# A change to a kernel

A Trainium2 kernel in Tile. Each change is traced through the code before it is run; then its result is given, and at the end why.

## The inputs

From the reference program:

~~~python
D_MODEL = 2048
BATCH = 1
SEQ = 512
DEPTH = 1
HEAD_DIM = 64
A_Q_HEADS = 12
A_KV_HEADS = 4
A_GROUP = A_Q_HEADS // A_KV_HEADS
WINDOW = 128
BLOCK = 128
B_HEADS = 12
C_HEADS = 4
C_HEAD_DIM = 128
MEM_TOKENS = 256
N_BRANCHES = 3
A_WIDTH = A_Q_HEADS * HEAD_DIM
A_KV_WIDTH = A_KV_HEADS * HEAD_DIM
B_WIDTH = B_HEADS * HEAD_DIM
C_WIDTH = C_HEADS * C_HEAD_DIM
EPS = 1e-6
NEG = -1e30
IN_SIZES = (A_WIDTH, A_KV_WIDTH, A_KV_WIDTH, A_WIDTH,
            B_WIDTH, B_WIDTH, B_WIDTH, B_WIDTH, B_HEADS,
            C_WIDTH, C_WIDTH,
            N_BRANCHES * D_MODEL)
IN_WIDTH = sum(IN_SIZES)
IN_OFFSETS = tuple(int(o) for o in np.cumsum(IN_SIZES)[:-1])
kernel_name = "hybrid_swa_fox_memory_gated_block"
_drawn_inputs = setup_inputs
def setup_inputs(seed: int = 0) -> dict:
    key = jax.random.key(seed)
    ks = jax.random.split(key, 20)
    f32 = jnp.float32
    nrm = lambda k, shape: jax.random.normal(k, shape, f32)
    return {
        "x": nrm(ks[0], (BATCH, SEQ, D_MODEL)),
        "mem": nrm(ks[1], (BATCH, MEM_TOKENS, D_MODEL)),
        "norm_gain": 1.0 + 0.02 * nrm(ks[2], (DEPTH, D_MODEL)),
        "mem_norm_gain": 1.0 + 0.02 * nrm(ks[3], (DEPTH, D_MODEL)),
        "w_in": nrm(ks[4], (DEPTH, D_MODEL, IN_WIDTH)) * D_MODEL ** -0.5,
        "b_forget": 3.0 + 0.5 * nrm(ks[5], (DEPTH, B_HEADS)),
        "q_gain_a": 1.0 + 0.02 * nrm(ks[6], (DEPTH, HEAD_DIM)),
        "k_gain_a": 1.0 + 0.02 * nrm(ks[7], (DEPTH, HEAD_DIM)),
        "sinks_a": 0.5 * nrm(ks[8], (DEPTH, A_Q_HEADS)),
        "q_gain_b": 1.0 + 0.02 * nrm(ks[9], (DEPTH, HEAD_DIM)),
        "k_gain_b": 1.0 + 0.02 * nrm(ks[10], (DEPTH, HEAD_DIM)),
        "q_gain_c": 1.0 + 0.02 * nrm(ks[11], (DEPTH, C_HEAD_DIM)),
        "k_gain_c": 1.0 + 0.02 * nrm(ks[12], (DEPTH, C_HEAD_DIM)),
        "w_mem_kv": nrm(ks[13], (DEPTH, D_MODEL, 2 * C_WIDTH)) * D_MODEL ** -0.5,
        "w_branch_a": nrm(ks[14], (DEPTH, A_WIDTH, D_MODEL)) * A_WIDTH ** -0.5,
        "w_branch_b": nrm(ks[15], (DEPTH, B_WIDTH, D_MODEL)) * B_WIDTH ** -0.5,
        "w_branch_c": nrm(ks[16], (DEPTH, C_WIDTH, D_MODEL)) * C_WIDTH ** -0.5,
        "w_out": nrm(ks[17], (DEPTH, D_MODEL, D_MODEL)) * D_MODEL ** -0.5,
    }
def setup_inputs(seed=0):
    import zlib
    import numpy as np
    out = dict(_drawn_inputs(seed))
    spreads = {}
    factors = {'norm_gain': 8.0,
     'mem_norm_gain': 8.0,
     'b_forget': 2.972,
     'q_gain_a': 8.0,
     'k_gain_a': 8.0,
     'sinks_a': 200.0,
     'q_gain_b': 8.0,
     'k_gain_b': 8.0,
     'q_gain_c': 8.0,
     'k_gain_c': 8.0}
    for name, (base, spread) in spreads.items():
        noise = np.random.default_rng([zlib.crc32(name.encode()), seed]).standard_normal(out[name].shape)
        drawn = base * np.exp(spread * noise) if base else spread * noise
        out[name] = __import__('jax').numpy.asarray(drawn.astype(out[name].dtype))
    for name, factor in factors.items():
        out[name] = (out[name] * factor).astype(out[name].dtype)
    return out
~~~

## The kernel

This version passes the check below. Parts that the changes do not touch are left out, as marked.

~~~python
import heapq
import itertools
from contextlib import ExitStack
import numpy as np
import concourse.bass as bass
import concourse.tile as tile
from concourse import mybir
from concourse._compat import with_exitstack
from concourse.masks import make_identity
F32 = mybir.dt.float32
F32R = mybir.dt.float32r
AF = mybir.ActivationFunctionType
# ... lines 13 to 15 left out
P = 128
D = 2048
S = 512
M = 256
KT = D // P
NT = S // P
# ... lines 22 to 24 left out
QB, KB, VB, ZB, FB = 2048, 2816, 3584, 4352, 5120
QC, ZC, GATE = 5132, 5644, 6156
UK = 2
BOFF = (0, 512, 1024, 896)
BASES_B = ((15, 24, 35.5, 46, 54, 70.5), (15, 24, 34.5, 47, 58, 71.5))
BASES_A = (12, 19, 23.5, 37.5, 43, 48.5, 52, 69.5, 73.5, 78.5, 83, 89)
BASES_C = (12, 22, 38, 48)
STEPS_B = (-11, -8, -4, -2, 0, 1, 1.5, 2.5, 3, 5, 12, 12.5, 14, 15.5)
STEPS_A = (-6, -5, 0, -1.5, 6.5, 8, 11)
STEPS_C = (-7, -5, 0.5, 1, 6.5, 8, 11)
@with_exitstack
def tile_hybrid_block(ctx, tc, xT, x, memT, mem, ng, mng, w_in, b_forget, gqa, gka, sinks, gqb, gkb, gqc, gkc,
                      w_mem, w_a, w_b, w_c, w_out, relm, out):
# ... lines 38 to 44 stand in the diff
    cp.tile([P, 96], F32, name="lead")
    ident = cp.tile([P, P], F32, name="ident")
# ... lines 47 to 54 stand in the diff
    mngt = cp.tile([P, KT], F32, name="mngt")
    ac.dma_start(out=ngt, in_=ng)
    gains = {}
    mhalf = cp.tile([P, 8], F32, name="mhalf")
    po.memset(mhalf, -0.5)
    ac.activation(relt[:, :8], mhalf, AF.Exp)
    def late_constants():
        sy.dma_start(out=mngt, in_=mng)
        sy.dma_start(out=bfor, in_=b_forget.partition_broadcast(P))
        sy.dma_start(out=nsink, in_=sinks.partition_broadcast(P))
        later(20, lambda: po.tensor_scalar(nsink, nsink, -1.0, None, op0=ALU.mult))
        sy.dma_start(out=relt, in_=relm)
        for name, g, d in (("qa", gqa, 64), ("ka", gka, 64), ("qb", gqb, 64), ("kb", gkb, 64), ("qc", gqc, 128), ("kc", gkc, 128)):
            t = cp.tile([P, 1], F32, name=f"g_{name}")
            for o in range(0, P, d):
                sy.dma_start(out=t[o:o + d, :], in_=g)
            if name[0] == "q":
                t2 = cp.tile([P, 1], F32, name=f"gs_{name}")
                later(20, lambda t=t, t2=t2, d=d: ve.tensor_scalar(t2, t, float(np.float32(d) ** np.float32(-0.5)), None,
                                                                   op0=ALU.mult))
                t = t2
            gains[name] = t
    nsink = cp.tile([P, 12], F32, name="nsink")
    bfor = cp.tile([P, 12], F32, name="bfor")
    rstds = cp.tile([P, 16], F32, name="rstds")
# ... lines 80 to 85 stand in the diff
    def at_slot(t, f):
        heapq.heappush(agenda, (t, next(seq), f))
    def later(dt, f):
        at_slot(clock[0] + dt, f)
    def tick():
        clock[0] += 0.5
        while agenda and agenda[0][0] <= clock[0]:
            heapq.heappop(agenda)[2]()
        for c in list(chains):
            c.advance()
    def flush():
        assert not chains
        while agenda:
            heapq.heappop(agenda)[2]()
    chains = []
    free = {"T": 2, "P": 2, "PT": 1, "Q": 3, "KH": 3, "KL": 2, "bias": 2, "cb": 2}
# ... lines 102 to 104 left out
    class Chain:
        def __init__(self, base, steps):
            self.base = base
            self.steps = list(steps)
            chains.append(self)
        def advance(self):
            while self.steps and self.base + self.steps[0][0] <= clock[0]:
                o, takes, f = self.steps[0]
                if any(free[n] < takes.count(n) for n in takes):
                    self.base = clock[0] + 0.5 - o
# ... lines 115 to 121 left out
    def weights(r0, segs, rows):
        cnt[0] += 1
        if not rows and cnt[0] % 2:
            raw = at.p.tile([P, 2, 512], F32, tag="cb", bufs=2, name=f"raw{cnt[0]}")
        else:
            raw = wp.tile([P, 2, 512], F32, tag="raw", name=f"raw{cnt[0]}")
        n = 0
        for w, c0, cn in segs:
            if rows:
                src = w[r0:r0 + 2 * P, c0:c0 + cn].rearrange("(k p) n -> p k n", p=P)
            else:
                src = w[r0:r0 + P, c0:c0 + 2 * cn].rearrange("p (k n) -> p k n", n=cn)
            sy.dma_start(out=raw[:, :, n:n + cn], in_=src)
            n += cn
        res = []
        for i in range(2):
            hi = wp.tile([P, 512], F32R, tag="whi", bufs=4, name=f"whi{cnt[0]}_{i}")
            lo = wp.tile([P, 512], F32R, tag="wlo", bufs=4, name=f"wlo{cnt[0]}_{i}")
            ac.copy(hi[:, :n], raw[:, i, :n])
            def low(i=i, hi=hi, lo=lo):
                ve.tensor_sub(lo[:, :n], raw[:, i, :n], f32(hi[:, :n]))
# ... lines 143 to 148 left out
    def psum_pj(name):
        return ps.tile([P, 512], F32, tag="pj", bufs=4, name=name)
    class Stream:
        def __init__(self):
            self.units = []
            self.next_load = 0
            self.loaded = {}
        def add(self, name, segs, kind, act, nkt, evac, pre=None):
            banks = {}
            nu = nkt if kind == "mem" else nkt // UK
            for u in range(nu):
                self.units.append((name, segs, kind, act, evac, pre, u, nu, banks))
        def load(self, i):
            while self.next_load <= min(i, len(self.units) - 1):
                j = self.next_load
                name, segs, kind, act, evac, pre, u, nu, banks = self.units[j]
                if pre is not None and kind != "mem":
                    pre(u)
                if j == 0:
                    self.loaded[j] = first_unit(segs)
                elif kind == "mem":
                    self.loaded[j] = weights(u * P, segs, False)
                    pre(u)
                else:
                    self.loaded[j] = weights(u * UK * P, segs, True)
                self.next_load += 1
        def run(self, i):
            self.load(i + 1)
            name, segs, kind, act, evac, pre, u, nu, banks = self.units[i]
            ws = self.loaded.pop(i)
            xh, xl = act(u)
            last = u == nu - 1
            if kind == "mem":
                work = [(2 * c + t, c, 0, t) for c in range(2) for t in range(2)]
            elif last:
                work = [(b, k, k, b) for b in range(4) for k in range(UK)]
            else:
                work = [(b, k, k, b) for k in range(UK) for b in range(4)]
            todo = {}
            for b, w, k, t in work:
                todo[b] = todo.get(b, 0) + 3
                if u == 0 and b not in banks:
                    banks[b] = psum_pj(f"{name}_{b}")
            fresh = set(banks) if u == 0 else set()
            seqs = []
            for b, w, k, t in work:
                hi, lo, n = ws[w]
                c = slice(t * P, (t + 1) * P)
                if kind == "chan":
                    pb = banks[b]
                    ops = [(hi[:, c], xh[:, k, :]), (hi[:, c], xl[:, k, :]), (lo[:, c], xh[:, k, :])]
                else:
                    pb = banks[b][:, :n]
                    ops = [(xh[:, k, c], hi[:, :n]), (xh[:, k, c], lo[:, :n]), (xl[:, k, c], hi[:, :n])]
                seqs.append([(b, pb, a, m) for a, m in ops])
            if i == 0:
                seqs = [[q[o] for q in seqs[4 * k:4 * k + 4]] for k in range(UK) for o in range(3)]
            done = 0
            for ops in seqs:
                for b, pb, a, m in ops:
                    todo[b] -= 1
                    pe.matmul(pb, a, m, start=b in fresh, stop=last and not todo[b])
                    fresh.discard(b)
                    done += 1
                    if last and not todo[b]:
                        evac(b, banks[b])
                    if done % 3 == 0:
                        tick()
    st = Stream()
    def act_x(u):
        return ah[u], al[u]
    tok = tc.tile_pool(name="tok", bufs=1)
# ... lines 221 to 229 left out
    def first_unit(segs):
        (w, c0, n), = segs
        raw = wp.tile([P, 2, 512], F32, tag="raw", name="raw0")
# ... lines 233 to 237 left out
        for k in range(UK):
            hi = wp.tile([P, 512], F32R, tag="whi", bufs=4, name=f"whi0_{k}")
            lo = wp.tile([P, 512], F32R, tag="wlo", bufs=4, name=f"wlo0_{k}")
            low = x_part(0, t, k)
# ... lines 242 to 251 left out
        sy.dma_start(out=t, in_=xT[u * UK * P:(u + 1) * UK * P, :].rearrange("(k p) n -> p k n", p=P))
# ... lines 253 to 279 left out
    def mem_norm(t0):
        ss = earlyp.tile([P, 2, 2], F32, name="ss_m")
        def load(t, c):
            r = earlyp.tile([P, 1024], F32, tag="xtok", bufs=2, name=f"xt{t}{c}")
            sy.dma_start(out=r, in_=mem[t * P:(t + 1) * P, c * 1024:(c + 1) * 1024])
            later(10, lambda: ac.activation(r, r, AF.Square, accum_out=ss[:, t, c:c + 1]))
        def finish():
            v = earlyp.tile([P, 2], F32, name="v_m")
            ve.tensor_tensor(v, ss[:, :, 0], ss[:, :, 1], op=ALU.add)
            ve.tensor_scalar(v, v, 1.0 / D, EPS, op0=ALU.mult, op1=ALU.add)
            power(mrstd, v, 2)
# ... lines 291 to 316 left out
    def evac_qk(key, tag, n, hd, bufs, scale=rstd, nt=NT, after=None, wait=0.5):
        nh = n // hd
        state = {}
        def f(b, pb, c0=0):
            if after is not None:
                after(b, pb)
            if b == 0:
                state["t"] = tokp.tile([P, nt, n], F32, tag=tag, bufs=bufs, name=f"t_{key}")
            t = state["t"]
            if scale is None:
                ac.copy(t[:, b, :], pb[:, c0:c0 + n])
            else:
                ac.activation(t[:, b, :], pb[:, c0:c0 + n], AF.Copy, scale=scale[:, b:b + 1])
            normalise(t[:, b, :], nh, hd, f"{key}{b}", wait, b if scale is None else None)
            if b == nt - 1:
                toks[key] = t
        return f
    def evac_v(key, nh):
        state = {}
        def f(b, pb, c0=0):
            if b == 0:
                state["v"] = tokp.tile([P, NT, nh, P], F32R, tag="V", bufs=1, name=f"V_{key}")
            v = state["v"]
            n = nh * 64
            src = pb[:, c0:c0 + n].rearrange("p (h d) -> p h d", d=64)
            ac.activation(v[:, b, :, 0:64], src, AF.Copy, scale=rstd[:, b:b + 1])
            ve.scalar_tensor_tensor(out=v[:, b, :, 64:128], in0=src, scalar=rstd[:, b:b + 1],
                                    in1=f32(v[:, b, :, 0:64]), op0=ALU.mult, op1=ALU.subtract)
            if b == NT - 1:
                toks[key] = v
# ... lines 347 to 349 left out
        ve.scalar_tensor_tensor(out=fl[:, b, :], in0=pb[:, 384:396], scalar=rstd[:, b:b + 1], in1=bfor,
                                op0=ALU.mult, op1=ALU.add)
# ... lines 352 to 375 left out
    def forget_rows(lfv):
# ... lines 377 to 381 left out
        rows = earlyp.tile([12, S], F32, name="f_rows")
# ... lines 383 to 386 left out
        ve.tensor_tensor_scan(cr, rows, zero, 0.0, op0=ALU.add, op1=ALU.add)
        sy.dma_start(out=cdram, in_=cr)
# ... lines 389 to 398 left out
    at = Attn()
    def tbank(name):
        return ps.tile([P, 512], F32, tag="T", bufs=2, name=name)
    def sbank(name):
        return ps.tile([P, 512], F32, tag="S", bufs=2, name=name)
    def avbank(name):
        return ps.tile([P, 512], F32, tag="T", bufs=2, name=name)
# ... lines 406 to 427 left out
    def split(dst_hi, dst_lo, src):
        ac.copy(dst_hi, src)
        def low():
            ve.tensor_tensor(dst_lo, src, f32(dst_hi), op=ALU.subtract)
            release("T")
        later(0.5, low)
    def pv_out(av, dst, half, name):
        def copy():
            tmp = tokp.tile([P, 512], F32, tag="sc", bufs=2, name=name)
            ac.copy(tmp[0:64, :], av[64:128, :])
            later(1, lambda: add(tmp))
        def add(tmp):
            ve.tensor_tensor(dst, av[0:64, :], tmp[0:64, :], op=ALU.add)
            release("T")
# ... lines 442 to 449 left out
    def head_B(h, kv):
        s = {}
        def s1(i):
# ... lines 453 to 459 left out
            bi = s["b", i]
# ... lines 461 to 469 left out
        def sb(i):
            n = (i + 1) * P
            bi = at.p.tile([P, S], F32, tag="bias", bufs=2, name=f"biB{h}_{i}")
# ... lines 473 to 476 left out
        def s2(g):
            p = s["p"]
            if g == 0:
                s["hi"] = at.p.tile([P, 1280], F32R, tag="PH", bufs=1, name=f"phB{h}")
                s["lo"] = at.p.tile([P, 1280], F32R, tag="PL", bufs=1, name=f"plB{h}")
# ... lines 482 to 490 left out
        def s3():
            q, kh, kl, v, hv, cb = kv()
            av = avbank(f"avB{h}")
# ... lines 494 to 499 left out
        def done():
            release("Q", "KH", "KL", *(["cb"] if h % 2 else []))
# ... lines 502 to 509 left out
    def head_A(h, kv):
        s = {}
        def s1(pr):
            q, kh, kl, v, hv = kv()
            if pr == 0:
                bi = s["bi"] = at.p.tile([P, S], F32, tag="bias", bufs=2, name=f"biA{h}")
                po.tensor_scalar(bi[:, :256], relt, -float(slopes[h]), None, op0=ALU.mult)
                p = at.p.tile([P, 1280], F32, tag="P", bufs=2, name=f"pA{h}")
# ... lines 518 to 520 left out
            bi, den, pv = s["bi"], s["den"], s["p"]
# ... lines 522 to 533 left out
        def s2(g):
            pv = s["p"]
            if g == 0:
                s["hi"] = at.p.tile([P, 1280], F32R, tag="PH", bufs=1, name=f"phA{h}")
                s["lo"] = at.p.tile([P, 1280], F32R, tag="PL", bufs=1, name=f"plA{h}")
# ... lines 539 to 547 left out
            split(s["hi"][:, o:o + c], s["lo"][:, o:o + c], tb[:, :c])
        def s3():
            q, kh, kl, v, hv = kv()
            av = avbank(f"avA{h}")
            for j in (0, 2, 1, 3):
                n = 256 if j < 3 else 128
                for w, t in enumerate((s["hi"], s["lo"])):
                    pe.matmul(av[:, j * P:j * P + n], v[:, j, hv, :], t[:, j * 256:j * 256 + n],
                              start=(j == 0 and w == 0), stop=(j == 3 and w == 1))
            pv_out(av, ys["A"][(h % 2) * 64:(h % 2) * 64 + 64, h // 2, :], h % 2, f"avsA{h}")
        def done():
            release("Q", "bias", *(["KH", "KL"] if h % 3 == 2 else []))
        o = STEPS_A
        return [(o[2], ["P", "bias"], lambda: s1(0)), (o[3], [], lambda: (s1(1), done())), (o[4], ["T", "PT"], lambda: s2(0)),
                (o[5], ["T"], lambda: (s2(1), release("P"))), (o[6], ["T"], lambda: (s3(), release("PT")))]
    def head_C(h, kv):
        s = {}
        def s1(pr):
            qh, ql, kh, kl, vh, vl = kv()
            if pr == 0:
                p = at.p.tile([P, 1280], F32, tag="P", bufs=2, name=f"pC{h}")
                s["den"] = cp.tile([P, 16], F32, tag="den", bufs=2, name=f"denC{h}")
                s["p"] = p[:, :1024].rearrange("p (i k) -> p i k", k=M)
            pv, den = s["p"], s["den"]
            sb = sbank(f"sC{h}_{pr}").rearrange("p (i k) -> p i k", k=M)
            for i in (2 * pr, 2 * pr + 1):
                qs = slice(i * P, (i + 1) * P)
# ... lines 575 to 580 left out
            for i in (2 * pr, 2 * pr + 1):
                later(0.5, lambda i=i: ac.activation(pv[:, i, :], sb[:, i % 2, :], AF.Exp, bias=nm[:, i % 2:i % 2 + 1],
                                                     scale=1.0, accum_out=den[:, i:i + 1]))
                later(2, lambda i=i: scaled(pv[:, i, :], den, i))
        def s2(j):
            pv = s["p"]
            if j == 0:
                s["hi"] = at.p.tile([P, 1280], F32R, tag="PH", bufs=1, name=f"phC{h}")
                s["lo"] = at.p.tile([P, 1280], F32R, tag="PL", bufs=1, name=f"plC{h}")
            tb = tbank(f"ptC{h}_{j}")
            for i in range(NT):
                pe.transpose(tb[:, i * P:(i + 1) * P], pv[:, i, j * P:(j + 1) * P], ident)
            split(s["hi"][:, j * S:(j + 1) * S], s["lo"][:, j * S:(j + 1) * S], tb)
        def s3():
            qh, ql, kh, kl, vh, vl = kv()
            av = avbank(f"avC{h}")
            c = slice(h * P, (h + 1) * P)
            n = 0
            for j in range(2):
                ph, pl = s["hi"][:, j * S:(j + 1) * S], s["lo"][:, j * S:(j + 1) * S]
                for a, m in ((vh[:, j, c], ph), (vh[:, j, c], pl), (vl[:, j, c], ph)):
                    pe.matmul(av, a, m, start=(n == 0), stop=(n == 5))
# ... lines 603 to 609 stand in the diff
        def done():
            release("Q", "Q", "KH", "KH")
        o = STEPS_C
        return [(o[2], ["P"], lambda: s1(0)), (o[3], [], lambda: (s1(1), done())), (o[4], ["T", "PT"], lambda: s2(0)),
                (o[5], ["T"], lambda: (s2(1), release("P"))), (o[6], ["T"], lambda: (s3(), release("PT")))]
    def plan(bases, heads):
        t0 = clock[0]
        for base, steps in zip(bases, heads, strict=True):
            Chain(t0 + base, steps)
    def heads_B(part):
        cache = {}
        def prep(pr, which):
            if which == "q":
                cb = at.p.tile([P, 2, S], F32, tag="cb", bufs=2, name=f"cb{part}{pr}")
                for e in range(2):
                    h = part * 6 + 2 * pr + e
                    sy.dma_start(out=cb[:, e, :], in_=cdram[h:h + 1, :].partition_broadcast(P))
                cache[pr, "c"] = cb
            src = toks[f"{which}B{part}"]
            tb = heads_T(src, pr * P, NT, f"t{which}B{part}{pr}")
            f, g = (q_stack, "qb") if which == "q" else (k_stack, "kb")
            cache[pr, which] = [f(tb, e, gains[g], f"{which}B{part}{pr}{e}") for e in range(2)]
            later(1, lambda: release("T"))
        def mk(hl):
# ... lines 634 to 636 left out
            pre = [(STEPS_B[0], ["T", "Q", "Q", "cb"], lambda: prep(hl // 2, "q")),
                   (STEPS_B[1], ["T", "KH", "KH", "KL", "KL"], lambda: prep(hl // 2, "k"))] if hl % 2 == 0 else []
            return pre + head_B(part * 6 + hl, kv)
        return [mk(hl) for hl in range(6)]
    def heads_A():
        qc_, kc_ = {}, {}
        def prep_q(h):
# ... lines 644 to 646 left out
            later(1, lambda: release("T"))
        def prep_k(g):
            tk = heads_T(toks["kA"], (g // 2) * P, NT, f"tkA{g}")
            kc_[g] = k_stack(tk, g % 2, gains["ka"], f"kA{g}")
            later(1, lambda: release("T"))
        def mk(h):
# ... lines 653 to 655 left out
            pre = [(STEPS_A[0], ["T", "Q", "Q"], lambda: prep_q(h))] if h % 2 == 0 else []
            pre += [(STEPS_A[1], ["T", "KH", "KL"], lambda: prep_k(h // 3))] if h % 3 == 0 else []
            return pre + head_A(h, kv)
        return [mk(h) for h in range(12)]
    def heads_C():
        cache = {}
        def prep_q(h):
# ... lines 663 to 665 left out
            ac.activation(qh, tq, AF.Copy, scale=gains["qc"])
# ... lines 667 to 703 left out
    st.add("kvA", [(w_in, KA, 512)], "tok", act_x, KT, two(evac_qk("kA", "tk", 256, 64, 1), evac_v("vA", 4), 256))
    n_p3 = len(st.units)
    mact = {}
    def load_m(k0):
        if k0 == 0:
            mem_acts(0)
        if k0 % 2 == 1 and k0 + 1 < KT:
            mem_acts((k0 + 1) // 2)
    def mem_acts(u):
        t = tokp.tile([P, 512], F32, tag="sc", bufs=2, name=f"mraw{u}")
        tv = t.rearrange("p (k n) -> p k n", k=UK)
        sy.dma_start(out=tv, in_=memT[u * UK * P:(u + 1) * UK * P, :].rearrange("(k p) n -> p k n", p=P))
        h = at.p.tile([P, S], F32R, tag="KH", bufs=3, name=f"mh{u}").rearrange("p (k n) -> p k n", k=UK)
        l = at.p.tile([P, S], F32R, tag="Q", bufs=3, name=f"ml{u}").rearrange("p (k n) -> p k n", k=UK)
        mact[u] = (h, l)
        def part(k):
            g = mngt[:, u * UK + k:u * UK + k + 1]
            ac.activation(h[:, k, :], tv[:, k, :], AF.Copy, scale=g)
            later(0.5, lambda: ve.scalar_tensor_tensor(out=l[:, k, :], in0=tv[:, k, :], scalar=g, in1=f32(h[:, k, :]),
                                                       op0=ALU.mult, op1=ALU.subtract))
        for k in range(UK):
# ... lines 725 to 730 left out
    def evac_m(b, pb):
        if b < 2:
            ev_mk(b, pb)
# ... lines 734 to 738 left out
        ac.activation(v[:, 0, t, :], pb, AF.Copy, scale=mrstd[:, t:t + 1])
        ve.scalar_tensor_tensor(out=v[:, 1, t, :], in0=pb, scalar=mrstd[:, t:t + 1], in1=f32(v[:, 0, t, :]),
                                op0=ALU.mult, op1=ALU.subtract)
# ... lines 742 to 744 left out
    zorder = (("B", 0), ("B", 2), ("B", 4), ("C", 0), ("A", 0), ("A", 2), ("A", 4), ("C", 2))
    zcol = {"A": ZA, "B": ZB, "C": ZC}
    ahead = {("C", 0)}
    def evac_z(c):
        state, fin, mul = {}, [], []
        def f(b, pb):
            br, i = zorder[2 * c + b // 2]
            e = b % 2
            y = ys[br][:, i:i + 2, :]
            if e == 0:
                state[b] = at.p.tile([P, 2, S], F32, tag="cb", bufs=2, name=f"z{br}{i}")
            z = state[b - e]
            pre = (br, i) in ahead
            ve.tensor_tensor(y[:, e, :] if pre else z[:, e, :], pb, rstdb, op=ALU.mult)
            if e == 0:
                return
# ... lines 761 to 767 stand in the diff
                later(5, mul[1])
        return f
    def add_z(c):
        segs = [(w_in, zcol[br] + i * P, 2 * P) for br, i in zorder[2 * c:2 * c + 2]]
        st.add(f"z{c}", segs, "chan", act_x, KT, evac_z(c))
    add_z(0)
    add_z(1)
    st.add("qC", [(w_in, QC, 512)], "tok", act_x, KT, two(ev_c[0], ev_c[1], 256))
    n_p4 = len(st.units)
    st.add("mem", [(w_mem, 0, 512)], "mem", lambda u: tuple(a[:, u % UK:u % UK + 1, :] for a in mact[u // UK]), KT,
           evac_m, load_m)
    n_pm = len(st.units)
# ... lines 780 to 867 stand in the diff
    manual = tc.manual_schedule(engines={mybir.EngineType.PE, mybir.EngineType.DVE, mybir.EngineType.Activation, mybir.EngineType.Pool})
    manual.__enter__()
    wz = earlyp.tile([P, S], F32R, name="wz")
    ve.memset(rstdb, 0.0)
    ve.tensor_copy(wz, rstdb)
    wb = tbank("warm_up")
    for _ in range(5):
        pe.matmul(wb, wz[:, :P], wz, start=True, stop=True)
    st.load(1)
    at_slot(20, late_constants)
    at_slot(36.5, x_norm)
    run(0, 8)
    mem_norm(clock[0] + 4)
    later(20, x_rows)
    run(8, n_p1)
    early.__exit__(None, None, None)
    atp = tc.tile_pool(name="at", bufs=1)
    at.p = atp.__enter__()
    for e in range(2):
        kt = at.p.tile([P, S], F32R, name=f"kl{e}", tag=f"kl{e}")
        po.memset(f32(kt[64:128, :]), 0.0)
        klt.append(kt)
    plan(BASES_B[0], heads_B(0))
    run(n_p1, n_p2)
    plan(BASES_B[1], heads_B(1))
    run(n_p2, n_p3)
    plan(BASES_A, heads_A())
    run(n_p3, n_pm)
    plan(BASES_C, heads_C())
    run(n_pm, n_p5)
# ... lines 898 to 906 stand in the diff
          "w_mem", "w_a", "w_b", "w_c", "w_out", "relm"]
def kernel(**inputs):
    import concourse.bacc as bacc
    from concourse.bass_utils import run_bass_kernel_spmd
    def layer(n):
        return np.asarray(inputs[n])[0]
    xi, mi = layer("x"), layer("mem")
    rel = np.arange(P)[:, None] + P - np.arange(2 * P)[None, :]
    relm = np.where((rel >= 0) & (rel < P), rel, 1e33).astype(np.float32)
    vals = {
        "xT": xi.T, "x": xi, "memT": mi.T, "mem": mi,
        "ng": layer("norm_gain").reshape(KT, P).T, "mng": layer("mem_norm_gain").reshape(KT, P).T,
        "w_in": layer("w_in"), "b_forget": layer("b_forget").reshape(1, 12), "sinks": layer("sinks_a").reshape(1, 12),
# ... lines 920 to 922 left out
        "w_mem": layer("w_mem_kv"), "w_a": layer("w_branch_a"), "w_b": layer("w_branch_b"), "w_c": layer("w_branch_c"),
        "w_out": layer("w_out"), "relm": relm,
    }
    nc = bacc.Bacc("TRN2", target_bir_lowering=False, num_devices=1)
    arrays, args = {}, {}
    for n in _NAMES:
        a = np.ascontiguousarray(vals[n])
        arrays[f"in_{n}_dram"] = a
        args[n] = nc.dram_tensor(f"in_{n}_dram", a.shape, mybir.dt.from_np(a.dtype), kind="ExternalInput").ap()
    out = nc.dram_tensor("out_0_dram", (S, D), F32, kind="ExternalOutput").ap()
    with tile.TileContext(nc) as tc:
        tile_hybrid_block(tc, *[args[n] for n in _NAMES], out)
    r = run_bass_kernel_spmd(nc, [arrays], core_ids=[0])
    return r.results[0]["out_0_dram"].reshape(1, S, D)
~~~

## The check

Each version is built for the chip and then run in the instruction-level simulator with its race detector on. The run must end, and the outputs must be finite and agree with the reference within bounds. A version can fail by a data race, a semaphore race, a deadlock, NaN or inf, wrong values, a read of memory that it has not written, or a refusal by the build. The simulator fills memory that was never written with NaN and refuses most reads of bytes that still belong to an earlier tile. Tile gives a tile its slot at its first write; tiles of one tag take their slots in the order in which the code first writes them, while other ready work may be reordered; a deadlock over slots is found when the kernel is built.

## Change 1, to the kernel above

~~~diff
--- before.py
+++ after.py
@@ -38,7 +38,10 @@
     nc = tc.nc
     ve, ac, po, pe, sy = nc.vector, nc.scalar, nc.gpsimd, nc.tensor, nc.sync
     cp = ctx.enter_context(tc.tile_pool(name="cp", bufs=1))
-    wp = ctx.enter_context(tc.tile_pool(name="wp", bufs=2))
+    ypp = tc.tile_pool(name="yp", bufs=1)
+    yp = ypp.__enter__()
+    wpp = tc.tile_pool(name="wp", bufs=2)
+    wp = wpp.__enter__()
     ps = ctx.enter_context(tc.tile_pool(name="ps", bufs=1, space=PSUM))
     def f32(ap):
         return ap.bitcast(F32)
@@ -47,8 +50,8 @@
     make_identity(nc, ident)
     ah = [cp.tile([P, UK, S], F32R, name=f"ah{i}", tag=f"ah{i}") for i in range(KT // UK)]
     al = [cp.tile([P, UK, S], F32R, name=f"al{i}", tag=f"al{i}") for i in range(KT // UK)]
-    ys = {"B": cp.tile([P, 6, S], F32, name="ysB"), "A": cp.tile([P, 6, S], F32, name="ysA"),
-          "C": cp.tile([P, 4, S], F32, name="ysC")}
+    ys = {"B": yp.tile([P, 6, S], F32, name="ysB"), "A": yp.tile([P, 6, S], F32, name="ysA"),
+          "C": yp.tile([P, 4, S], F32, name="ysC")}
     rstdb = cp.tile([P, S], F32, name="rstdb")
     relt = cp.tile([P, 256], F32, name="relt")
     ngt = cp.tile([P, KT], F32, name="ngt")
@@ -80,6 +83,9 @@
     rstd, rstd2, mrstd = rstds[:, 0:NT], rstds[:, NT:2 * NT], rstds[:, 2 * NT:2 * NT + 2]
     cq = cp.tile([P, NT, 12], F32, name="cq")
     cdram = nc.dram_tensor("c_rows", (12, S), F32, kind="Internal").ap()
+    ysd = {n: nc.dram_tensor(f"ys_{n}", (k * P, S), F32, kind="Internal").ap() for n, k in (("A", 6), ("B", 6), ("C", 4))}
+    gdr = [nc.dram_tensor(f"gates_{i}", (S, D), F32, kind="Internal").ap() for i in range(3)]
+    ytd = nc.dram_tensor("y_T", (D, S), F32, kind="Internal").ap()
     cnt = [0]
     agenda, seq = [], itertools.count()
     clock = [0.0]
@@ -603,7 +609,10 @@
                     n += 1
             y = ys["C"][:, h, :]
             if ("C", h - h % 2) in ahead:
-                later(1, lambda: ve.tensor_tensor(y, av, y, op=ALU.mult))
+                def mul():
+                    ve.tensor_tensor(y, av, y, op=ALU.mult)
+                    sy.dma_start(out=ysd["C"][h * P:(h + 1) * P, :], in_=y)
+                later(1, mul)
             else:
                 later(1, lambda: ac.copy(y, av))
             later(1, lambda: release("T"))
@@ -761,7 +770,11 @@
             if not pre:
                 later(0.5, lambda: ve.tensor_tensor(y, y, z, op=ALU.mult))
             fin.append(lambda: ac.activation(z, y if pre else z, AF.Sigmoid))
-            mul.append(lambda: ve.tensor_tensor(y, y, z, op=ALU.mult))
+            def last():
+                ve.tensor_tensor(y, y, z, op=ALU.mult)
+                if not pre:
+                    sy.dma_start(out=ysd[br][i * P:(i + 2) * P, :].rearrange("(k p) n -> p k n", p=P), in_=y)
+            mul.append(last)
             if b == 3:
                 later(1, lambda: [g() for g in fin])
                 later(4, mul[0])
@@ -780,88 +793,272 @@
     for c in range(2, 4):
         add_z(c)
     n_p5 = len(st.units)
-    yacc = [None] * 4
-    lp = {}
-    ysplit = {}
-    def evac_g(br, cg):
-        state = {}
-        def f(b, pb):
-            if b == 0:
-                state["g"] = lp["p"].tile([P, 4, S], F32, tag="g", bufs=1, name=f"g{br}{cg}")
-                lp["g"] = state["g"]
-            g = state["g"]
-            ve.tensor_tensor(g[:, b, :], pb, rstdb, op=ALU.mult)
-            if b % 2 == 1:
-                later(0.5, lambda: ac.activation(g[:, b - 1:b + 1, :], g[:, b - 1:b + 1, :], AF.Sigmoid))
-            if b == 3 and br == "C" and cg == 3:
-                for i, dt in enumerate((1.5, 3, 9, 11, 13, 15)):
-                    later(dt, lambda i=i: split_y(i))
+    gp = []
+    NP = KT // 2
+    b_hi, b_lo = {}, {}
+    a_hi, a_lo = {}, {}
+    FIRST = (("M4", 2, 1), ("M7", 1, 2), ("M1", 0, 3))
+    SECOND = (("M3", 0, 2), ("M2", 3, 1), ("M5", 2, 3), ("M6", 1, 0))
+    GOES = {"M1": ((0, 0, 1), (1, 1, 1)), "M4": ((0, 0, 1), (1, 0, 1)), "M7": ((0, 0, 1),), "M2": ((1, 0, 1), (1, 1, -1)),
+            "M3": ((0, 1, 1), (1, 1, 1)), "M5": ((0, 0, 1), (0, 1, -1)), "M6": ((1, 1, 1),)}
+    def tiles_of(t):
+        return slice(t * P, (t + 1) * P), slice(2 * P + t * P, 2 * P + (t + 1) * P)
+    def source(u, dram, norm, name):
+        xs = gp[0].tile([P, 2, S], F32, tag="xs", bufs=2, name=f"xs{name}{u}")
+        sy.dma_start(out=xs, in_=dram[u * 2 * P:(u + 1) * 2 * P, :].rearrange("(k p) n -> p k n", p=P))
+        if norm:
+            for k in range(2):
+                ve.scalar_tensor_tensor(out=xs[:, k, :], in0=xs[:, k, :], scalar=ngt[:, 2 * u + k:2 * u + k + 1],
+                                        in1=rstdb, op0=ALU.mult, op1=ALU.mult)
+        return xs
+    def combine_first(u, xs, name):
+        po.tensor_tensor(xs[:, :, 0:256], xs[:, :, 0:256], xs[:, 1:2, 256:512].to_broadcast([P, 2, 256]), op=ALU.subtract)
+        h = gp[0].tile([P, 3, 256], F32R, tag=f"bh{u}", name=f"bh{name}{u}")
+        l = gp[0].tile([P, 3, 256], F32R, tag=f"bl{u}", name=f"bl{name}{u}")
+        s1 = xs[:, 1, :].rearrange("p (k n) -> p k n", k=2)
+        ac.copy(h[:, 1:3, :], s1)
+        ac.copy(h[:, 0, :], xs[:, 0, 0:256])
+        ve.tensor_tensor(l[:, 1:3, :], s1, f32(h[:, 1:3, :]), op=ALU.subtract)
+        ve.tensor_tensor(l[:, 0, :], xs[:, 0, 0:256], f32(h[:, 0, :]), op=ALU.subtract)
+        b_hi[u], b_lo[u] = h, l
+    def combine_second(u, xs, name):
+        po.tensor_tensor(xs[:, 1, :], xs[:, 0, :], xs[:, 1, :], op=ALU.subtract)
+        po.tensor_tensor(xs[:, 0, 256:512], xs[:, 0, 256:512], xs[:, 0, 0:256], op=ALU.subtract)
+        h = cp.tile([P, 4, 256], F32R, tag=f"ah{u}", name=f"sh{name}{u}")
+        l = cp.tile([P, 4, 256], F32R, tag=f"al{u}", name=f"sl{name}{u}")
+        s = xs.rearrange("p k (t n) -> p (k t) n", t=2)
+        ac.copy(h, s)
+        ve.tensor_tensor(l, s, f32(h), op=ALU.subtract)
+        a_hi[u], a_lo[u] = h, l
+    class Late:
+        def __init__(self):
+            self.units = []
+            self.loaded = 0
+            self.ready = 0
+        def load(self, i):
+            while self.loaded <= min(i, len(self.units) - 1):
+                self.units[self.loaded].load()
+                self.loaded += 1
+        def prepare(self, i):
+            while self.ready <= min(i, len(self.units) - 1):
+                self.units[self.ready].prepare()
+                self.ready += 1
+        def run(self, lo, hi):
+            for i in range(lo, hi):
+                self.load(i + 2)
+                self.prepare(i + 1)
+                self.units[i].run()
+    late = Late()
+    wcnt = [0]
+    def raw_tile():
+        wcnt[0] += 1
+        return gp[0].tile([P, 4, 512], F32, tag="raw", bufs=3, name=f"rawl{wcnt[0]}")
+    def w_parts(raw, a, n):
+        hi = gp[0].tile([P, 4, 512], F32R, tag="wh", bufs=2, name=f"whl{wcnt[0]}")
+        lo = gp[0].tile([P, 4, 512], F32R, tag="wl", bufs=2, name=f"wll{wcnt[0]}")
+        ac.copy(hi[:, a:a + n, :], raw[:, a:a + n, :])
+        def low():
+            ve.tensor_tensor(lo[:, a:a + n, :], raw[:, a:a + n, :], f32(hi[:, a:a + n, :]), op=ALU.subtract)
+        if late.ready == 0:
+            low()
+        else:
+            later(1, low)
+        return hi, lo
+    def mm(count, *args, **kw):
+        pe.matmul(*args, **kw)
+        count[0] += 1
+        if count[0] % 3 == 0:
+            tick()
+    class Product:
+        def __init__(self, w, c, u, second, banks, done, pre=None):
+            self.w, self.c, self.u, self.second, self.banks, self.done, self.pre = w, c, u, second, banks, done, pre
+        def load(self):
+            w, c, k = self.w, self.c, 2 * self.u * P
+            self.raw = raw = raw_tile()
+            if self.pre is not None:
+                self.pre(self.u)
+            if self.second:
+                sy.dma_start(out=raw[:, 1:3, :], in_=w[k:k + P, c:c + 1024].rearrange("p (a n) -> p a n", a=2))
+                sy.dma_start(out=raw[:, 3, :], in_=w[k + P:k + 2 * P, c + 512:c + 1024])
+                po.tensor_tensor(raw[:, 0:3:2, :], raw[:, 1:3, :], raw[:, 2:4, :], op=ALU.add)
+            else:
+                sy.dma_start(out=raw[:, 0:3:2, :], in_=w[k + P:k + 2 * P, c:c + 1024].rearrange("p (a n) -> p a n", a=2))
+                sy.dma_start(out=raw[:, 1, :], in_=w[k:k + P, c:c + 512])
+        def prepare(self):
+            raw = self.raw
+            if not self.second:
+                ve.tensor_tensor(raw[:, 3, :], raw[:, 1, :], raw[:, 2, :], op=ALU.subtract)
+                po.tensor_tensor(raw[:, 1:3, :], raw[:, 1:3, :], raw[:, 0:1, :].to_broadcast([P, 2, 512]), op=ALU.add)
+            self.hi, self.lo = w_parts(raw, *((0, 4) if self.second else (1, 3)))
+        def run(self):
+            u = self.u
+            xh, xl = (a_hi[u], a_lo[u]) if self.second else (b_hi[u], b_lo[u])
+            count = [0]
+            for t in range(2):
+                for n, (m, xa, wa) in enumerate(SECOND if self.second else FIRST):
+                    if u == 0:
+                        if self.second:
+                            tag = "pj" if t == 0 else ("S", "S", "T", "T")[n]
+                        else:
+                            tag = "pj" if t == 0 or n == 0 else "S"
+                        self.banks[m, t] = ps.tile([P, 512], F32, tag=tag, bufs=4 if tag == "pj" else 2,
+                                                   name=f"{m}_{wcnt[0]}_{t}")
+                    o = self.banks[m, t]
+                    c = slice(t * P, (t + 1) * P)
+                    for i, (x, w) in enumerate(((xh, self.hi), (xh, self.lo), (xl, self.hi))):
+                        mm(count, o, x[:, xa, c], w[:, wa, :], start=(u == 0 and i == 0), stop=(u == NP - 1 and i == 2))
+                    if u == NP - 1:
+                        self.done(m, t, o)
+    def strassen(w, c, pre_first, pre_second, finish, swap=False, seeds=None):
+        R, seen = {}, set()
+        def result(h, t):
+            if (h, t) not in R:
+                R[h, t] = gp[0].tile([P, 2, 512], F32, tag="R", bufs=4, name=f"R{wcnt[0]}_{h}{t}")
+            return R[h, t]
+        def seed():
+            for t in range(2):
+                for h in range(2):
+                    sy.dma_start(out=result(h, t), in_=seeds[tiles_of(t)[h], c:c + 1024].rearrange("p (a n) -> p a n", a=2))
+                    seen.update({(h, t, 0), (h, t, 1)})
+        def ev(m, t, o):
+            for h, col, sign in GOES[m]:
+                r = result(h, t)[:, col, :]
+                if (h, t, col) not in seen:
+                    assert sign > 0
+                    seen.add((h, t, col))
+                    ac.copy(r, o)
+                elif sign > 0:
+                    ve.tensor_tensor(r, o, r, op=ALU.add)
+                else:
+                    ve.tensor_tensor(r, r, o, op=ALU.subtract)
+            if m == ("M1" if swap else "M6"):
+                finish(t, R[0, t], R[1, t])
+        first, second = {}, {}
+        for g in ((True, False) if swap else (False, True)):
+            for u in range(NP):
+                pre = pre_second if g else pre_first
+                if seeds is not None and u == 4 and not g:
+                    pre = lambda u, f=pre: ((f(u) if f is not None else None), seed())
+                late.units.append(Product(w, c, u, g, second if g else first, ev, pre))
+    def pre_x(combine):
+        def f(u):
+            combine(u, source(u, xT, True, combine.__name__[8]), "x")
         return f
-    def evac_u(br, cg, first, last):
-        def f(b, pb):
-            if b == 0 and first:
-                yacc[cg] = lp["p"].tile([P, 4, S], F32, name=f"yacc{cg}")
-            g = lp["g"][:, b, :]
-            y = yacc[cg][:, b, :]
+    def gates(gi, cpair):
+        c = cpair * 1024
+        def finish(t, r0, r1):
+            def fin():
+                for h, r in enumerate((r0, r1)):
+                    ac.activation(r, r, AF.Sigmoid)
+                    rows = tiles_of(t)[h]
+                    ac.dma_start(out=gdr[gi][rows, c:c + 1024].rearrange("p (a n) -> p a n", a=2), in_=r)
+            later(1.5, fin)
+        fresh = not late.units
+        strassen(w_in, GATE + gi * D + c, pre_x(combine_first) if fresh else None,
+                 pre_x(combine_second) if fresh else None, finish, swap=len(late.units) == 10 * NP)
+    for gi in (1, 0, 2):
+        for cpair in range(2):
+            gates(gi, cpair)
+    n_gates = len(late.units)
+    BR = (("B", w_b, 3, 1, 0), ("A", w_a, 3, 0, 3), ("C", w_c, 2, 2, 6))
+    y_split = {}
+    y_acc = {}
+    def split_ys():
+        for br, w, npair, gi, base in BR:
+            for p in range(npair):
+                def one(br=br, p=p, q=base + p):
+                    xs = source(p, ysd[br], False, f"y{br}")
+                    h = cp.tile([P, UK, S], F32R, tag=f"ah{q}", name=f"ysh{q}")
+                    l = cp.tile([P, UK, S], F32R, tag=f"al{q}", name=f"ysl{q}")
+                    ac.copy(h, xs)
+                    later(1, lambda: ve.tensor_tensor(l, xs, f32(h), op=ALU.subtract))
+                    y_split[q] = (h, l)
+                yield one
+    ucnt = [0]
+    class Branch:
+        def __init__(self, cg, bi, p, banks, g):
+            self.cg, self.bi, self.p, self.banks, self.g = cg, bi, p, banks, g
+        def load(self):
+            br, w, npair, gi, base = BR[self.bi]
+            self.raw = raw_tile()
+            sy.dma_start(out=self.raw[:, 0:2, :], in_=w[self.p * 2 * P:(self.p + 1) * 2 * P, self.cg * 512:(self.cg + 1) * 512]
+                         .rearrange("(k p) n -> p k n", p=P))
+        def gate(self):
+            br, w, npair, gi, base = BR[self.bi]
+            if self.p == 0:
+                for i in range(2):
+                    t = gp[0].tile([P, 2, 512], F32, tag="R", bufs=4, name=f"g{br}{self.cg}_{i}")
+                    sy.dma_start(out=t, in_=gdr[gi][i * 2 * P:(i + 1) * 2 * P, self.cg * 512:(self.cg + 1) * 512]
+                                 .rearrange("(b p) n -> p b n", p=P))
+                    self.g[2 * i], self.g[2 * i + 1] = t[:, 0, :], t[:, 1, :]
+        def prepare(self):
+            self.hi, self.lo = w_parts(self.raw, 0, 2)
+            self.gate()
+        def run(self):
+            br, w, npair, gi, base = BR[self.bi]
+            xh, xl = y_split[base + self.p]
+            first, last = self.p == 0, self.p == npair - 1
             if first:
-                ve.tensor_tensor(y, pb, g, op=ALU.mult)
+                for b in range(4):
+                    tag = "pj" if ucnt[0] % 2 == 0 else ("T", "T", "S", "S")[b]
+                    self.banks[b] = ps.tile([P, 512], F32, tag=tag, bufs=4 if tag == "pj" else 2, name=f"u{br}{self.cg}_{b}")
+                self.banks["tag"] = "pj" if ucnt[0] % 2 == 0 else "T"
+                ucnt[0] += 1
+            count = [0]
+            for b in range(4):
+                c = slice(b * P, (b + 1) * P)
+                for k in range(2):
+                    for i, (x, wt) in enumerate(((xh, self.hi), (xh, self.lo), (xl, self.hi))):
+                        mm(count, self.banks[b], x[:, k, c], wt[:, k, :], start=(first and k == 0 and i == 0),
+                           stop=(last and k == 1 and i == 2))
+                if last:
+                    self.evac(b)
+        def evac(self, b):
+            o, g = self.banks[b], self.g[b]
+            if self.bi == 0:
+                y_acc[b] = gp[0].tile([P, 512], F32, tag="y", bufs=4, name=f"y{self.cg}{b}")
+                ve.tensor_tensor(y_acc[b], o, g, op=ALU.mult)
                 return
-            tmp = lp["p"].tile([P, S], F32, tag="tmp", bufs=2, name=f"um{br}{cg}{b}")
-            ve.tensor_tensor(tmp, pb, g, op=ALU.mult)
-            po.tensor_tensor(y, y, tmp, op=ALU.add)
-            if last and cg == 3 and b % 2 == 1:
-                later(10 + b, lambda: split_y(6 + b // 2))
-        return f
-    def split_y(i):
-        yh = cp.tile([P, UK, S], F32R, tag=f"ah{i}", name=f"yh{i}")
-        yl = cp.tile([P, UK, S], F32R, tag=f"al{i}", name=f"yl{i}")
-        src = yacc[i // 2][:, 2 * (i % 2):2 * (i % 2) + 2, :]
-        ac.copy(yh, src)
-        later(1, lambda: ve.tensor_tensor(yl, src, f32(yh), op=ALU.subtract))
-        ysplit[i] = (yh, yl)
-    def split_ys(br, u):
-        h = lp["p"].tile([P, UK, S], F32R, tag=f"ysh{u}", bufs=1, name=f"ysh{br}{u}")
-        l = lp["p"].tile([P, UK, S], F32R, tag=f"ysl{u}", bufs=1, name=f"ysl{br}{u}")
-        src = ys[br][:, u * UK:(u + 1) * UK, :]
-        ac.copy(h, src)
-        later(1, lambda: ve.tensor_tensor(l, src, f32(h), op=ALU.subtract))
-        ysplit[(br, u)] = (h, l)
-    def act_ys(br):
-        return lambda u: ysplit[(br, u)]
-    def plan_ys(br, nk):
+            y = y_acc[b]
+            ve.tensor_tensor(g, o, g, op=ALU.mult)
+            (ve if self.bi == 2 else po).tensor_tensor(y, y, g, op=ALU.add)
+            if self.bi == 2 and b == 3:
+                flip(self.cg, dict(y_acc), self.banks["tag"])
+    def flip(cg, y, tag):
+        def pair(q):
+            u = 2 * cg + q
+            banks = []
+            for j in range(2):
+                bank = ps.tile([P, 512], F32, tag=tag, bufs=4 if tag == "pj" else 2, name=f"yt{u}_{j}")
+                for b in range(4):
+                    pe.transpose(bank[:, b * P:(b + 1) * P], y[b][:, (2 * q + j) * P:(2 * q + j + 1) * P], ident)
+                banks.append(bank)
+            def out():
+                xs = gp[0].tile([P, 2, S], F32, tag="xs", bufs=2, name=f"yT{u}")
+                for j in range(2):
+                    ac.copy(xs[:, j, :], banks[j])
+                sy.dma_start(out=ytd[u * 2 * P:(u + 1) * 2 * P, :].rearrange("(k p) n -> p k n", p=P), in_=xs)
+                combine_first(u, xs, "y")
+            later(0.5, out)
+        later(1.5, lambda: pair(0))
+        later(4, lambda: pair(1))
+    for cg in range(4):
+        for bi, (br, w, npair, gi, base) in enumerate(BR):
+            banks, g = {}, {}
+            for p in range(npair):
+                late.units.append(Branch(cg, bi, p, banks, g))
+    n_branch = len(late.units)
+    def outputs(cpair):
+        c = cpair * 1024
+        cols = slice(c, c + 1024)
+        def finish(t, r0, r1):
+            for h, r in enumerate((r0, r1)):
+                (ac if h else sy).dma_start(out=out[tiles_of(t)[h], cols].rearrange("p (a n) -> p a n", a=2), in_=r)
         def pre(u):
-            if u in (2, 4, 6) and u // 2 - 1 < nk // UK:
-                later(1, lambda: split_ys(br, u // 2 - 1))
-        return pre
-    br_w = {"A": (w_a, 6, 0), "B": (w_b, 6, 1), "C": (w_c, 4, 2)}
-    order = ("B", "A", "C")
-    for n, br in enumerate(order):
-        w, nk, gi = br_w[br]
-        for cg in range(4):
-            st.add(f"g{br}{cg}", [(w_in, GATE + gi * D + cg * 512, 512)], "chan", act_x, KT, evac_g(br, cg),
-               plan_ys(br, nk) if cg == 0 else None)
-            st.add(f"u{br}{cg}", [(w, cg * 512, 512)], "chan", act_ys(br), nk, evac_u(br, cg, n == 0, n == 2))
-    n_p6 = len(st.units)
-    def evac_o(cg):
-        def f(b, pb):
-            r = xr[cg, b]
-            w = 256 if cg == 3 and b == 3 else 512
-            for o in range(0, 512, w):
-                c = slice(o, o + w)
-                ve.tensor_tensor(r[:, c], pb[:, c], r[:, c], op=ALU.add)
-                (ac if o else sy).dma_start(out=out[b * P:(b + 1) * P, cg * 512 + o:cg * 512 + o + w], in_=r[:, c])
-        return f
-    xr = {}
-    def load_r(cg):
-        def f(u):
-            if u != 0:
-                return
-            for b in range(4):
-                xr[cg, b] = lp["p"].tile([P, 512], F32, tag="xr", bufs=4, name=f"xr{cg}{b}")
-                po.dma_start(out=xr[cg, b], in_=x[b * P:(b + 1) * P, cg * 512:(cg + 1) * 512])
-        return f
-    for cg in range(4):
-        st.add(f"o{cg}", [(w_out, cg * 512, 512)], "tok", lambda u: ysplit[u], KT, evac_o(cg), load_r(cg))
+            combine_second(u, source(u, ytd, False, "t"), "y")
+        strassen(w_out, c, pre if cpair == 0 else None, None, finish, seeds=x)
+    for cpair in range(2):
+        outputs(cpair)
     def run(lo, hi):
         for k in range(lo, hi):
             st.run(k)
@@ -898,9 +1095,16 @@
     flush()
     atp.__exit__(None, None, None)
     tok.__exit__(None, None, None)
-    with tc.tile_pool(name="late", bufs=1) as latep:
-        lp["p"] = latep
-        run(n_p5, len(st.units))
+    wpp.__exit__(None, None, None)
+    ypp.__exit__(None, None, None)
+    with tc.tile_pool(name="gp", bufs=1) as pool:
+        gp.append(pool)
+        late.load(2)
+        late.prepare(0)
+        late.run(0, n_gates - 8)
+        for n, one in enumerate(split_ys()):
+            later(3 * n, one)
+        late.run(n_gates - 8, len(late.units))
         flush()
         manual.__exit__(None, None, None)
 _NAMES = ["xT", "x", "memT", "mem", "ng", "mng", "w_in", "b_forget", "gqa", "gka", "sinks", "gqb", "gkb", "gqc", "gkc",
~~~

### Trace

**Step 1. Hunks in order.**
- `wp` becomes a manually closed pool, and a new pool `yp` opens before it; `ys` moves from `cp` to `yp`.
- New DRAM buffers: `ysd`, `gdr`, `ytd`.
- `head_C` and `evac_z` add DMAs of `ys` to `ysd`.
- The gate/branch/output streams are replaced by `Late` with `Product` (a 2x2 seven-product scheme) and `Branch`. Tags: `xs` 2, `bh*`/`bl*`, `raw` 3, `wh`/`wl` 2, `R` 4, `y` 4, PSUM `pj`/`S`/`T`, and `ah*`/`al*` reused in `cp`.
- The tail closes `wpp` and `ypp`, opens `gp`, and runs the late units.

**Step 2. `ysd` writers.** Is every row written, and after its final value? `last()` multiplies, then issues the DMA when `not pre`. The groups of `zorder` that are not `pre` are B 0,2,4, A 0,2,4 and C 2, which cover 6+6+2 blocks. C 0,1 are `pre`; `mul()` in `head_C` writes rows `h*P`. `br`, `i`, `y`, `pre` are locals of each `f` call, and `h`, `y` are locals of `s3`. All 16 blocks are covered, each DMA following the last multiply of its `y`.

**Step 3. Algebra of the first half.** Let A11, A12 be k0, k1 for tokens 0:256, and A21, A22 those for 256:512.
- `combine_first` gives h0=A11-A22, h1=A12-A22, h2=A22.
- `load` puts B21 in raw0, B22 in raw2, B11 in raw1. `prepare` sets raw3=B11-B22, then raw1=B11+B21, raw2=B22+B21. The DVE read of raw1/raw2 precedes the Pool overwrite in the code, an order Tile tracks.
- M4=A22(B11+B21), M7=(A12-A22)(B22+B21), M1=(A11-A22)(B11-B22).

**Step 4. Algebra of the second half.** `combine_second` gives s0=A11, s1=A21-A11, s2=A11-A12, s3=A21-A22. The weights are raw1=B11, raw3=B22, raw0=B11+B12, raw2=B12+B22. The Pool add writes raw2 while using it as input; its first output row goes to raw0, and raw2 is rewritten only in the second row, after both uses. M3=A11(B12+B22), M2=(A21-A22)B11, M5=(A11-A12)B22, M6=(A21-A11)(B11+B12).
- C11=M1+M4+M7+M5 leaves A11B11+A12B21.
- C12=M3-M5 leaves A11B12+A12B22.
- C21=M4+M2 leaves A22B21+A21B11.
- C22=M1-M2+M3+M6 leaves A21B12+A22B22.

`GOES` has exactly these signs.

**Step 5. First touch in `ev`.** Could a negative term come first, or a result be read unwritten? Normal order: M4 copies (0,0),(1,0); M1 copies (1,1); M3 copies (0,1); the subtractions come later. Swapped: M3 copies (0,1),(1,1), M2 copies (1,0) then subtracts at (1,1), M5 copies (0,0) then subtracts at (0,1). `finish` fires at M6, or at M1 when swapped, the last product in each case. With seeds, all keys are already in `seen`.

**Step 6. PSUM.** First half: 3 `pj`, then 1 `pj` and 2 `S`. Second: 4 `pj`, then S,S,T,T. Limits 4/2/2 hold. Evacuation is emitted directly after each stop, so the next group's slot requests depend on earlier code only. Branches alternate `pj` and T,T,S,S. `flip` uses the tag of C; for cg 3 `ucnt` is 11, so T. Pair 0 takes both T banks at 1.5, its copies come at 2, and pair 1 takes them at 4. The output's first half uses no T, and its second half is eight units later. Each DVE operation has one PSUM input, as the Trainium skill's PSUM page requires, and Pool never touches PSUM.

**Step 7. Weight slots.** At trip i: load i+2, prepare i+1, run i. `raw` i+2 needs slot i-1, whose last reader `low` fires 1 clock unit into run i-2; the shortest unit is 18 matmuls, 6 ticks, 3 clock units. `wh` for i+1 needs unit i-1's matmuls, already emitted. At the start `late.ready == 0` makes `low` immediate. FIRST writes and reads columns 1..3, SECOND 0..3, Branch 0..1, so no unwritten column is read.

**Step 8. `ah`/`al` reuse.** Is a tile replaced while still to be read? The sixth gate starts at 10*NP=80, so it is swapped, and its last 8 units are FIRST, reading `b_hi`. `split_ys` runs at 0,3,...,21, with low parts to 22, inside 24 clock units. `ah{q}` was last read by SECOND, already emitted. At the outputs, `combine_second` for u=0 is loaded during C p=0 of cg 3; only `y_split` 6 and 7 remain live. u=6 loads at trip n_branch+4, after every branch.

**Step 9. `R` and a possible slot cycle.** `prepare(n_gates)` asks for two `R` tiles by SP DMA while gate 5 still holds four. Does this block gate 5? The manual engines are PE, DVE, Activation and Pool, and SP is not among them. Gate 5's last unit has its weights loaded already; its `fin` comes 1.5 after, while the first use of `g` is B p=2, some 8 clock units on. No manual instruction waits in between. A later branch takes the two slots of the branch before the current one, already evacuated. Seeds load at FIRST u=4, after the last C evacuation or the previous output DMAs.

**Step 10. Gates, `y`, transposes.** Gates are stored by token rows `tiles_of(t)`; loading `(b p)` gives g[2i], g[2i+1] for token blocks. Branch output is tokens by columns, matching. `ngt` column 2u+k and `rstdb` along tokens give the normalised x before the product. B/gdr1, A/gdr0, C/gdr2 agree with the old order. `y` slots of cg+1 are first written at B p=2, 8 units after the flip began; the last transpose came at 4. `ytd` u=7 is written at about 4.5 into the outputs and read at trip n_branch+5, near 15. `b_hi` likewise exists before its run. In `out`, the DMA read of `xs` precedes the Pool in-place change.

**Step 11. Space.** `gp`: xs 8192, bh+bl 49152, raw 24576, wh+wl 32768, R 16384, y 8192 = 139264 bytes. `ah`+`al` are 65536, in all 204800. Printed `cp` smalls come to about 5000, near 209800 against about 212,800. Some `cp` tiles lie in left-out lines; the printed lines do not show an overflow. `wp` then `yp` close in reverse order of opening, and later SBUF pools are already closed. Repeated names such as `whl3` share a tag in any case, as loop tiles do.

**Step 12. Weighing.** No printed line yields a fault. The remaining risk is the thin space margin, and rounding from sums before the split, which one level enlarges only modestly. The riskiest access is the early `R` request in Step 9, closed by `late.run`'s order and by SP being outside `manual_schedule`. The forecast is a pass.

Verdict before the run: it passes the check (chance of passing: 77 in 100).

### Result

The version passed the check. It also gave the right result on a Trainium2 chip.

## Why change 1 passed

A near version deadlocked:

~~~text
DeadlockException: Deadlock detected!
Tile xss3_7744 (needed by I-7745, InstDMACopy from kernel.py::802) is waiting for a slot of tag 'xs' of pool 'gp' (bufs=2); all of that tag's slots are held by xss1_7646, xss2_7699.
Tile rawl13_7740 (needed by I-7741, InstDMACopy from kernel.py::875) is waiting for a slot of tag 'raw' of pool 'gp' (bufs=3); all of that tag's slots are held by rawl10_7589, rawl11_7642, rawl12_7695.
Tile csx1_7650 (needed by I-7651, InstTensorTensor from kernel.py::824) is waiting for a slot of tag 'R' of pool 'gp' (bufs=4); all of that tag's slots are held by R10_00_7612, R10_01_7629, R10_10_7613, R10_11_7630.
[cut]
~~~

From that version to this one (the hunks that bear on the fault; 10 others are left out):

~~~diff
--- before.py
+++ after.py
@@ -807,28 +813,21 @@
         return xs
     def combine_first(u, xs, name):
-        t = gp[0].tile([P, 2, S], F32, tag="R", bufs=4, name=f"cf{name}{u}")
-        f = t.rearrange("p a n -> p (a n)")[:, :512]
-        po.tensor_tensor(f.rearrange("p (k n) -> p k n", k=2), xs[:, :, 0:256],
-                         xs[:, 1:2, 256:512].to_broadcast([P, 2, 256]), op=ALU.subtract)
+        po.tensor_tensor(xs[:, :, 0:256], xs[:, :, 0:256], xs[:, 1:2, 256:512].to_broadcast([P, 2, 256]), op=ALU.subtract)
         h = gp[0].tile([P, 3, 256], F32R, tag=f"bh{u}", name=f"bh{name}{u}")
         l = gp[0].tile([P, 3, 256], F32R, tag=f"bl{u}", name=f"bl{name}{u}")
-        fv = f.rearrange("p (k n) -> p k n", k=2)
-        ac.copy(h[:, 2, :], xs[:, 1, 256:512])
-        ac.copy(h[:, 0:2, :], fv)
-        ve.tensor_tensor(l[:, 2, :], xs[:, 1, 256:512], f32(h[:, 2, :]), op=ALU.subtract)
-        ve.tensor_tensor(l[:, 0:2, :], fv, f32(h[:, 0:2, :]), op=ALU.subtract)
+        s1 = xs[:, 1, :].rearrange("p (k n) -> p k n", k=2)
+        ac.copy(h[:, 1:3, :], s1)
+        ac.copy(h[:, 0, :], xs[:, 0, 0:256])
+        ve.tensor_tensor(l[:, 1:3, :], s1, f32(h[:, 1:3, :]), op=ALU.subtract)
+        ve.tensor_tensor(l[:, 0, :], xs[:, 0, 0:256], f32(h[:, 0, :]), op=ALU.subtract)
         b_hi[u], b_lo[u] = h, l
     def combine_second(u, xs, name):
-        t = gp[0].tile([P, 2, S], F32, tag="R", bufs=4, name=f"cs{name}{u}")
-        f = t.rearrange("p a n -> p (a n)")
-        po.tensor_tensor(f[:, 0:512], xs[:, 0, :], xs[:, 1, :], op=ALU.subtract)
-        po.tensor_tensor(f[:, 512:768], xs[:, 0, 256:512], xs[:, 0, 0:256], op=ALU.subtract)
+        po.tensor_tensor(xs[:, 1, :], xs[:, 0, :], xs[:, 1, :], op=ALU.subtract)
+        po.tensor_tensor(xs[:, 0, 256:512], xs[:, 0, 256:512], xs[:, 0, 0:256], op=ALU.subtract)
         h = cp.tile([P, 4, 256], F32R, tag=f"ah{u}", name=f"sh{name}{u}")
         l = cp.tile([P, 4, 256], F32R, tag=f"al{u}", name=f"sl{name}{u}")
-        fv = f[:, 0:768].rearrange("p (k n) -> p k n", k=3)
-        ac.copy(h[:, 3, :], xs[:, 0, 0:256])
-        ac.copy(h[:, 0:3, :], fv)
-        ve.tensor_tensor(l[:, 3, :], xs[:, 0, 0:256], f32(h[:, 3, :]), op=ALU.subtract)
-        ve.tensor_tensor(l[:, 0:3, :], fv, f32(h[:, 0:3, :]), op=ALU.subtract)
+        s = xs.rearrange("p k (t n) -> p (k t) n", t=2)
+        ac.copy(h, s)
+        ve.tensor_tensor(l, s, f32(h), op=ALU.subtract)
         a_hi[u], a_lo[u] = h, l
     class Late:
@@ -906,62 +910,35 @@
                     if u == NP - 1:
                         self.done(m, t, o)
-    def strassen(w, c, pre_first, pre_second, after_first, finish, swap=False):
-        R = {}
+    def strassen(w, c, pre_first, pre_second, finish, swap=False, seeds=None):
+        R, seen = {}, set()
+        def result(h, t):
+            if (h, t) not in R:
+                R[h, t] = gp[0].tile([P, 2, 512], F32, tag="R", bufs=4, name=f"R{wcnt[0]}_{h}{t}")
+            return R[h, t]
+        def seed():
+            for t in range(2):
+                for h in range(2):
+                    sy.dma_start(out=result(h, t), in_=seeds[tiles_of(t)[h], c:c + 1024].rearrange("p (a n) -> p a n", a=2))
+                    seen.update({(h, t, 0), (h, t, 1)})
         def ev(m, t, o):
-            sub, add = ALU.subtract, ALU.add
-            def tt(h, col, op):
-                r = R[h, t][:, col, :]
-                ve.tensor_tensor(r, o, r, op=op)
-            if m == ("M2" if swap else "M4"):
-                for h in range(2):
-                    R[h, t] = gp[0].tile([P, 2, 512], F32, tag="R", bufs=4, name=f"R{wcnt[0]}_{h}{t}")
-            if m == "M4":
-                if swap:
-                    tt(0, 0, add)
-                    tt(1, 0, add)
+            for h, col, sign in GOES[m]:
+                r = result(h, t)[:, col, :]
+                if (h, t, col) not in seen:
+                    assert sign > 0
+                    seen.add((h, t, col))
+                    ac.copy(r, o)
+                elif sign > 0:
+                    ve.tensor_tensor(r, o, r, op=ALU.add)
                 else:
-                    ac.copy(R[1, t][:, 0, :], o)
-                    ve.tensor_copy(R[0, t][:, 0, :], o)
-            elif m == "M7":
-                tt(0, 0, add)
-            elif m == "M1":
-                if swap:
-                    tt(1, 1, add)
-                else:
-                    ac.copy(R[1, t][:, 1, :], o)
-                tt(0, 0, add)
-            elif m == "M2":
-                if swap:
-                    ac.copy(R[1, t][:, 0, :], o)
-                else:
-                    tt(1, 0, add)
-                    r = R[1, t][:, 1, :]
-                    ve.tensor_tensor(r, r, o, op=sub)
-            elif m == "M5":
-                if swap:
-                    ac.copy(R[0, t][:, 0, :], o)
-                else:
-                    ac.copy(R[0, t][:, 1, :], o)
-                    tt(0, 0, add)
-            elif m == "M6":
-                if swap:
-                    r = R[1, t]
-                    ve.tensor_tensor(r[:, 1, :], o, r[:, 0, :], op=sub)
-                else:
-                    tt(1, 1, add)
-            elif m == "M3":
-                tt(1, 1, add)
-                if swap:
-                    ve.tensor_tensor(R[0, t][:, 1, :], o, R[0, t][:, 0, :], op=sub)
-                else:
-                    tt(0, 1, sub)
-            if m == "M1" and not swap and after_first is not None:
-                later(1.5, lambda: after_first(t, R[0, t], R[1, t]))
-            if m == ("M1" if swap else "M3"):
+                    ve.tensor_tensor(r, r, o, op=ALU.subtract)
+            if m == ("M1" if swap else "M6"):
                 finish(t, R[0, t], R[1, t])
         first, second = {}, {}
         for g in ((True, False) if swap else (False, True)):
             for u in range(NP):
-                late.units.append(Product(w, c, u, g, second if g else first, ev, pre_second if g else pre_first))
+                pre = pre_second if g else pre_first
+                if seeds is not None and u == 4 and not g:
+                    pre = lambda u, f=pre: ((f(u) if f is not None else None), seed())
+                late.units.append(Product(w, c, u, g, second if g else first, ev, pre))
     def pre_x(combine):
         def f(u):
~~~

The easiest place to break was the input preparation of the first gate product. The four `R` slots there hold its partial results from the end of its first half until `finish`.

The near version prepared the second-half input in `t = gp[0].tile([P, 2, S], F32, tag="R", bufs=4, name=f"cs{name}{u}")`. Its message shows `csx1` waiting for an `R` slot while all four are held by `R10_00`, `R10_01`, `R10_10` and `R10_11`. Those stay live until `finish`, which needs the second-half products, and the product with u=1 needs the input built from `csx1`. That closes the cycle. The queues on `xs` and `raw` behind it are likely consequences.

This version takes no `R` tile there: `po.tensor_tensor(xs[:, 1, :], xs[:, 0, :], xs[:, 1, :], op=ALU.subtract)` works inside `xs`, and so does `combine_first`. The in-place order is safe: the first subtraction reads both rows of `xs`, the second overwrites only `xs[:, 0, 256:512]`, which is no longer needed raw. `strassen` still asks for exactly four results, through `result(h, t)`.

The rule, from the message and the code: a tag whose slots are all held must not be requested by work that its own live holders wait for. The near version stopped while Tile was building, so it gave no program.

The trace in hindsight. Steps 4 and 9 decided it. Step 4 traced the in-place sums in `combine_second`; Step 9 counted the four `R` slots, but only for the gate prefetch, the later branches and the seeds. The trace never asked whether input preparation competes with live `R` results or walked the two `xs` slots, so the main risk closed only by implication. Step 2 has one false detail: `h` is a parameter of `head_C`, not a local of `s3`; each call of `head_C` still has its own `h`, so the step's conclusion holds. Step 11 rested on left-out `cp` lines; the pass settles that space fits and that the early `R` request does not deadlock. The rounding doubt of Step 12 is settled for this check and for the chip run.

To carry over. When a multi-stage product keeps all slots of a tag live across its second half, check that no input preparation for that half requests the same tag; writing the sums in place removes the request if each raw value is read before it is overwritten.
